# A change to a kernel

A Trainium2 kernel in Tile for eight cores. Each change is traced through the code before it is run; then its result is given, and at the end why.

## The inputs

From the reference program:

~~~python
D_MODEL = 1024
BATCH = 1
SEQ = 256
DEPTH = 2
HEAD_DIM = 64
MLA_HEADS = 6
MLA_NOPE = 64
MLA_ROPE = 32
MLA_V = 64
MLA_Q_RANK = 256
MLA_KV_RANK = 128
ROPE_THETA = 10000.0
MLA_Q_BLOCK = 128
MOBA_HEADS = 6
MOBA_BLOCK = 256
MOBA_TOPK = 3
MOBA_Q_CHUNK = 32
DIL_PATTERNS = ((128, 1), (512, 4), (2048, 16))
DIL_GROUP_HEADS = 4
DIL_HEADS = DIL_GROUP_HEADS * len(DIL_PATTERNS)
N_ALIBI = DIL_HEADS + MOBA_HEADS
N_BRANCHES = 3
D_FF = 2816
NORM_EPS = 1e-6
NEG_INF = -1e30
MLA_IN = MLA_Q_RANK + MLA_KV_RANK + MLA_ROPE
MOBA_IN = 3 * MOBA_HEADS * HEAD_DIM
DIL_IN = 3 * DIL_HEADS * HEAD_DIM
GATE_IN = N_BRANCHES * D_MODEL
IN_COLS = MLA_IN + MOBA_IN + DIL_IN + GATE_IN
MLA_OUT = MLA_HEADS * MLA_V
MOBA_OUT = MOBA_HEADS * HEAD_DIM
DIL_OUT = DIL_GROUP_HEADS * HEAD_DIM
kernel_name = 'hybrid_mla_moba_dilated_block'
_drawn_inputs = setup_float32
def setup_float32(seed: int = 0) -> dict:
    key = jax.random.key(0)
    ks = jax.random.split(key, 20)
    def nrm(k, shape, fan_in):
        return jax.random.normal(k, shape, jnp.float32) * (fan_in ** -0.5)
    def gain(k, shape):
        return 1.0 + 0.01 * jax.random.normal(k, shape, jnp.float32)
    return {
        'x': jax.random.normal(ks[0], (BATCH, SEQ, D_MODEL), jnp.float32),
        'ffn1_norm': gain(ks[1], (DEPTH, D_MODEL)),
        'ffn1_w_gate': nrm(ks[2], (DEPTH, D_MODEL, D_FF), D_MODEL),
        'ffn1_w_up': nrm(ks[3], (DEPTH, D_MODEL, D_FF), D_MODEL),
        'ffn1_w_down': nrm(ks[4], (DEPTH, D_FF, D_MODEL), D_FF),
        'mix_norm': gain(ks[5], (DEPTH, D_MODEL)),
        'w_in': nrm(ks[6], (DEPTH, D_MODEL, IN_COLS), D_MODEL),
        'q_norm': gain(ks[7], (DEPTH, MLA_Q_RANK)),
        'w_uq': nrm(ks[8], (DEPTH, MLA_Q_RANK, MLA_HEADS * (MLA_NOPE + MLA_ROPE)), MLA_Q_RANK),
        'kv_norm': gain(ks[9], (DEPTH, MLA_KV_RANK)),
        'w_ukv': nrm(ks[10], (DEPTH, MLA_KV_RANK, MLA_HEADS * (MLA_NOPE + MLA_V)), MLA_KV_RANK),
        'w_br_mla': nrm(ks[11], (DEPTH, MLA_OUT, D_MODEL), MLA_OUT),
        'w_br_moba': nrm(ks[12], (DEPTH, MOBA_OUT, D_MODEL), MOBA_OUT),
        'w_br_dil': nrm(ks[13], (DEPTH, DIL_OUT, D_MODEL), DIL_OUT),
        'w_out': nrm(ks[14], (DEPTH, D_MODEL, D_MODEL), D_MODEL),
        'ffn2_norm': gain(ks[15], (DEPTH, D_MODEL)),
        'ffn2_w_gate': nrm(ks[16], (DEPTH, D_MODEL, D_FF), D_MODEL),
        'ffn2_w_up': nrm(ks[17], (DEPTH, D_MODEL, D_FF), D_MODEL),
        'ffn2_w_down': nrm(ks[18], (DEPTH, D_FF, D_MODEL), D_FF),
        'final_norm': gain(ks[19], (D_MODEL,)),
    }
def setup_float32(seed=0):
    import zlib
    import numpy as np
    out = dict(_drawn_inputs(seed))
    spreads = {}
    factors = {'ffn1_norm': 8.0,
     'mix_norm': 8.0,
     'q_norm': 8.0,
     'kv_norm': 8.0,
     'ffn2_norm': 8.0,
     'final_norm': 5.682}
    for name, (base, spread) in spreads.items():
        noise = np.random.default_rng([zlib.crc32(name.encode()), seed]).standard_normal(out[name].shape)
        drawn = base * np.exp(spread * noise) if base else spread * noise
        out[name] = jnp.asarray(drawn.astype(out[name].dtype))
    for name, factor in factors.items():
        out[name] = (out[name] * factor).astype(out[name].dtype)
    return out
def setup_inputs():
    return {k: jnp.asarray(v).astype(jnp.bfloat16) for k, v in setup_float32(0).items()}
~~~

## The kernel

This version passes the check below. Parts that the changes do not touch are left out, as marked.

~~~python
import numpy as np
import ml_dtypes
import concourse.bass as bass
from concourse import mybir
F32 = mybir.dt.float32
F16 = mybir.dt.float16
BF = mybir.dt.bfloat16
I32 = mybir.dt.int32
A = mybir.AluOpType
AF = mybir.ActivationFunctionType
AX = mybir.AxisListType.X
NCORE = 8
GROUPS = [list(range(8))]
T = 128
# ... lines 15 to 20 stand in the diff
    return {
        "ffn1_w_gate": col, "ffn1_w_up": col, "ffn1_w_down": col,
        "ffn2_w_gate": col, "ffn2_w_up": col, "ffn2_w_down": col,
        "w_br_mla": col, "w_br_moba": col, "w_br_dil": col, "w_out": col,
    }
class Cols:
    def __init__(self):
        self.n = 0
        self.at = {}
    def add(self, name, width):
        self.at[name] = (self.n, self.n + width)
        self.n += width
def _tables():
    bf = ml_dtypes.bfloat16
    slopes = (2.0 ** (-8.0 * np.arange(1, 19, dtype=np.float32) / 18)).astype(np.float32)
# ... lines 36 to 47 stand in the diff
    offs = np.zeros((8, 16), np.int32)
    inv = 10000.0 ** (-np.arange(0, 32, 2, dtype=np.float32) / 32)
    ang = pos[:, None].astype(np.float32) * inv[None, :]
    cos, sin = np.cos(ang).T.astype(np.float32), np.sin(ang).T.astype(np.float32)
    cos, sin = np.concatenate([cos, cos]), np.concatenate([sin, sin])
    for r in range(8):
        B = lambda n: tb[r][:, cb.at[n][0]:cb.at[n][1]]
        Fl = lambda n: tf[r][:, cf.at[n][0]:cf.at[n][1]]
        mla = r in (4, 5)
        for u in range(3):
            ok = dist >= 0
            if mla:
                b = np.where(ok, 0.0, NEG)
            else:
                if r < 4:
                    s = slopes[u * 4 + r]
                    ok = [ok & (dist <= 128), ok & (dist % 4 == 0), ok & (dist % 16 == 0)][u]
                else:
                    s = slopes[12 + 3 * (r - 6) + u]
                b = np.where(ok, -s * dist, NEG)
            b = b.astype(np.float32)
            hi = b.astype(bf).astype(np.float32)
            lo = np.where(b > -1e29, b - hi, 0.0)
            B("bh0")[:, u * 128:(u + 1) * 128] = hi[:128, :128]
            B("bl0")[:, u * 128:(u + 1) * 128] = lo[:128, :128]
# ... lines 73 to 103 stand in the diff
        for u in range(3):
            for v in range(3):
# ... lines 106 to 117 stand in the diff
            k = [c + 768 for c in q]
            v = [c + 1536 for c in q]
        elif r >= 6:
            q = [M0 + (3 * (r - 6) + u) * 64 for u in range(3)]
            k = [c + 384 for c in q]
            v = [c + 768 for c in q]
        if mla:
# ... lines 125 to 128 left out
        offs[r, 9] = 288 * (r - 4) if mla else 0
        offs[r, 10] = 384 * (r - 4) if mla else 0
    return tb.astype(bf), tf, offs, cb.at, cf.at
def kernel(tc, ins, outs):
# ... lines 133 to 137 left out
    id_np = np.eye(128, dtype=np.float32)
    idb_d = nc.inline_tensor(id_np.astype(ml_dtypes.bfloat16), name="tabidb")
    idh_d = nc.inline_tensor(id_np.astype(np.float16), name="tabidh")
    from contextlib import ExitStack
    with ExitStack() as es:
        cpool = es.enter_context(tc.sbuf_pool(name="const", bufs=1))
# ... lines 144 to 153 stand in the diff
        def wdma(out, in_):
            i = nc.sync.dma_start(out=out, in_=in_)
            ins_ = i.ins
            if len(chain) >= 3:
                tc.add_manual_dep(ins_, chain[-3].name,
# ... lines 159 to 162 left out
        idb = cpool.tile([128, 128], BF, name="idb")
        idh = cpool.tile([128, 128], F16, name="idh")
        nrm = cpool.tile([128, 128], BF, name="nrm")
        tb = cpool.tile([128, tb_np.shape[2]], BF, name="tb")
        tf = cpool.tile([128, tf_np.shape[2]], F32, name="tf")
        ot_off = cpool.tile([1, 16], I32, name="ot")
        xin = [work.tile([128, 1024], BF, name=f"xin{s}", tag="out_t") for s in STREAMS]
        xo_in = cpool.tile([128, 2, 128], BF, name="xo_in")
        x3 = ins["x"][0].rearrange("(s p) d -> p s d", p=128)
        for s in STREAMS:
# ... lines 173 to 175 left out
        rows = {}
        n = 0
        for v in ("ffn1_norm", "mix_norm", "ffn2_norm", "final_norm", "q_norm", "kv_norm"):
            src = ins[v].rearrange("(c f) -> c f", f=128) if v == "final_norm" else ins[v].rearrange("l (c f) -> (l c) f", f=128)
            k = src.shape[0]
            nc.scalar.dma_start(out=nrm[n:n + k, :], in_=src)
            rows[v] = n
            n += k
        for i, v in enumerate(("ffn1_norm", "mix_norm", "ffn2_norm")):
            for l in range(2):
                rows[v, l] = i * 2 + l
        rows["final"] = 6
# ... lines 188 to 190 left out
        nc.scalar.dma_start(out=idh[:], in_=idh_d[:, :])
        W = [dict(), dict()]
        def load_ffn(l, f):
            wg = wpool.tile([128, 8, 352], BF, name="wg", tag="wg", bufs=3)
            wu = wpool.tile([128, 8, 352], BF, name="wu", tag="wu", bufs=3)
            wda = wpool.tile([128, 8, 2, 128], BF, name="wda", tag="wda", bufs=3)
            wdb = wpool.tile([96, 8, 128], BF, name="wdb", tag="wdb", bufs=3)
            g = ins[f"{f}_w_gate"][l].rearrange("(c p) d -> p c d", p=128)
# ... lines 199 to 204 stand in the diff
                wdma(wda[:, r:r + 4], d[r:r + 4, :256].rearrange("r (p c) d -> p r c d", c=2))
            wdma(wdb[:], d[:, 256:].rearrange("r p d -> p r d"))
            W[l][f] = (wg, wu, wda, wdb)
        def tbs(n):
            return tb[:, CB[n][0]:CB[n][1]]
        def tfs(n, p0=0, p1=128):
            return tf[p0:p1, CF[n][0]:CF[n][1]]
# ... lines 212 to 216 left out
        def load_tb():
            h = tb_np.shape[2] // 2
            wdma(tb[:, :h], tb_d[bass.ds(pid, 1)].rearrange("o p f -> (o p) f")[:, :h])
            wdma(tb[:, h:], tb_d[bass.ds(pid, 1)].rearrange("o p f -> (o p) f")[:, h:])
        def load_mix(l):
            w = {}
            w1 = wpool.tile([128, 8, 9, 64], BF, name="w1", tag="w1", bufs=2)
# ... lines 224 to 229 left out
            wuq = wpool.tile([128, 2, 288], BF, name="wuq", tag="wuq", bufs=2)
            wdma(wuq[:], ins["w_uq"][l].rearrange("(c p) d -> p c d", p=128)[:, :, bass.ds(offs[9], 288)])
            wkv = wpool.tile([128, 3, 128], BF, name="wkv", tag="wkv", bufs=2)
            wdma(wkv[:].rearrange("p u e -> p (u e)"), ins["w_ukv"][l][:, bass.ds(offs[10], 384)])
            if l == 0:
                load_tb()
            bra = wpool.tile([128, 8, 128], BF, name="bra", tag="bra", bufs=2)
            brb = wpool.tile([64, 8, 128], BF, name="brb", tag="brb", bufs=2)
# ... lines 238 to 245 left out
            wo = wpool.tile([128, 8, 128], BF, name="wo", tag="wo", bufs=2)
            wdma(wo[:], ins["w_out"][l].rearrange("(c p) d -> p c d", p=128))
            w.update(w1=w1, wgt=wgt, bra=bra, brb=brb, wo=wo, wuq=wuq, wkv=wkv)
            W[l]["mix"] = w
# ... lines 250 to 281 stand in the diff
        hrb = [rpool.tile([96, 8, T], F16, name=f"hrb{s}") for s in STREAMS]
        ara = [rpool.tile([128, 8, T], F16, name=f"ara{s}") for s in STREAMS]
# ... lines 284 to 291 stand in the diff
        nc.tensor.transpose(gps[:], nrm[:], idb[:])
        gT = cpool.tile([128, 128], F32, name="gT")
        nc.vector.tensor_copy(gT[:], gps[:])
        gsel = cpool.tile([128, 7, 8], F32, name="gsel")
        nc.vector.tensor_tensor(gsel[:], gT[:, :56].rearrange("p (v c) -> p v c", c=8),
                                tfs("one").unsqueeze(1).to_broadcast([128, 7, 8]), op=A.mult)
        gown = cpool.tile([128, 7], F32, name="gown")
        nc.vector.tensor_reduce(gown[:], gsel[:], axis=AX, op=A.add)
        load_tables()
        load_mix(0)
        load_ffn(0, "ffn2")
        load_ffn(1, "ffn1")
        load_mix(1)
        load_ffn(1, "ffn2")
        cc = es.enter_context(tc.collective(replica_groups=GROUPS, shared_outs=allr, sems=7 * 2 * 2 * 2))
        sem_i = [0]
        def bcast(dst, src, rep):
            sem = cc.sems[sem_i[0]]
# ... lines 310 to 483 stand in the diff
            m = work.tile([128, 3], F32, name="m")
# ... lines 485 to 493 stand in the diff
            nc.vector.tensor_tensor(mm[:], m[:].unsqueeze(1).to_broadcast([128, 3, 3]),
# ... lines 495 to 504 stand in the diff
            D = work.tile([128, 3], F32, name="D")
            nc.vector.tensor_reduce(D[:], dd[:], axis=AX, op=A.add)
# ... lines 507 to 513 stand in the diff
                for u in range(3):
                    nc.tensor.matmul(pt[:, u * T:(u + 1) * T], lhsT=p[:, u, kb * T:(kb + 1) * T], rhs=dg[:, u, :], start=True, stop=True)
                if kb == 0:
# ... lines 517 to 586 stand in the diff
                for c in range(4):
                    nc.tensor.transpose(xt[:, c * 128:(c + 1) * 128], X[s][:, hlf * 4 + c, :], idh[:])
                if hlf == 0:
                    nc.vector.tensor_scalar(ot[:, :512], xt[:], rs[:, 0:1], None, op0=A.mult)
                else:
                    nc.scalar.activation(ot[:, 512:], xt[:], AF.Copy, scale=rs[:, 0:1])
            nc.sync.dma_start(out=outs[0][0, s * T:(s + 1) * T, :], in_=ot[:])
~~~

## The check

Each version is built for the chip and then run in the instruction-level simulator with its race detector on. The run must end, and the outputs must be finite and agree with the reference within bounds. A version can fail by a data race, a semaphore race, a deadlock, NaN or inf, wrong values, a read of memory that it has not written, or a refusal by the build. The simulator fills memory that was never written with NaN and refuses most reads of bytes that still belong to an earlier tile. Tile gives a tile its slot at its first write; tiles of one tag take their slots in the order in which the code first writes them, while other ready work may be reordered; a deadlock over slots is found when the kernel is built.

## Change 1, to the kernel above

~~~diff
--- before.py
+++ after.py
@@ -15,6 +15,7 @@
 STREAMS = (0, 1)
 ALL8 = ("core_a", "core_b", "hbm")
 EPS = 1e-6
+ENGINES = {mybir.EngineType.PE, mybir.EngineType.Activation, mybir.EngineType.DVE}
 NEG = -1e30
 def input_shard_spec():
     col = (None, None, ALL8)
@@ -36,12 +37,11 @@
     pos = np.arange(256)
     dist = (pos[:, None] - pos[None, :]).astype(np.float32)
     cb = Cols()
-    for n, w in (("bh0", 384), ("bl0", 384), ("bh1", 768), ("bl1", 768), ("iq", 576), ("ik2", 288), ("ik3", 288),
-                 ("ik3r", 32), ("iv1", 192), ("iv4", 192), ("oq", 128), ("ok", 128)):
+    for n, w in (("bh0", 384), ("bl0", 384), ("bh1", 768), ("bl1", 768), ("iq", 384), ("ik2", 192), ("ik3", 64),
+                 ("ikr", 96), ("ikrr", 96), ("iv1", 192), ("iv4", 192), ("oq", 1), ("ok", 1)):
         cb.add(n, w)
     cf = Cols()
-    for n, w in (("fm", 1), ("fa", 1), ("epsz", 1), ("qs", 1), ("pen", 9), ("flag", 9), ("eps", 1), ("forty", 1), ("one", 8),
-                 ("cq", 256), ("sq", 256), ("ck", 256), ("sk", 256)):
+    for n, w in (("fm", 1), ("epsz", 2), ("qs", 1), ("pen", 9), ("flag", 9), ("one", 8), ("rope", 1024)):
         cf.add(n, w)
     tb = np.zeros((8, 128, cb.n), np.float32)
     tf = np.zeros((8, 128, cf.n), np.float32)
@@ -73,31 +73,30 @@
             B("bh1")[:, u * 256:(u + 1) * 256] = hi[128:]
             B("bl1")[:, u * 256:(u + 1) * 256] = lo[128:]
         i64 = np.arange(64)
-        i32 = np.arange(32)
         i16 = np.arange(16)
         if not mla:
-            iq = B("iq").reshape(128, 2, 3, 96)
+            iq = B("iq").reshape(128, 2, 3, 64)
             iq[i64, 0, 0, i64] = 1
             iq[64 + i64, 0, 1, i64] = 1
             iq[i64, 1, 2, i64] = 1
-            ik2 = B("ik2").reshape(128, 3, 96)
+            ik2 = B("ik2").reshape(128, 3, 64)
             ik2[i64, 0, i64] = 1
             ik2[64 + i64, 1, i64] = 1
-            ik3 = B("ik3").reshape(128, 3, 96)
-            ik3[i64, 2, i64] = 1
+            B("ik3")[i64, i64] = 1
             B("iv1")[64 + i64, 128 + i64] = 1
             B("iv4")[np.arange(128), np.arange(128)] = 1
         else:
-            ik3 = B("ik3").reshape(128, 3, 96)
-            for u in range(3):
-                ik3[i32, u, 64 + i32] = 1
-            B("ik3r")[16 + i16, i16] = -1
-            B("ik3r")[i16, 16 + i16] = 1
+            ikr = B("ikr").reshape(128, 3, 32)
+            ikrr = B("ikrr").reshape(128, 3, 32)
+            for u in range(3):
+                ikr[i16, u, i16] = 1
+                ikr[16 + i16, u, 16 + i16] = 1
+                ikrr[16 + i16, u, i16] = -1
+                ikrr[i16, u, 16 + i16] = 1
             B("oq")[:] = 1.0 / 256
             B("ok")[:] = 1.0 / 128
         Fl("one")[:, r] = 1.0
         Fl("fm")[:] = 1.0 if mla else 0.0
-        Fl("fa")[:] = 0.0 if mla else 1.0
         Fl("epsz")[:] = EPS if mla else 1.0
         Fl("qs")[:] = 96 ** -0.5 if mla else 0.125
         joint = r < 4
@@ -106,12 +105,16 @@
                 on = joint or u == v
                 Fl("pen")[:, u * 3 + v] = 0.0 if on else NEG
                 Fl("flag")[:, u * 3 + v] = 1.0 if on else 0.0
-        Fl("eps")[:] = EPS
-        Fl("forty")[:] = 40.0
-        Fl("cq")[64:96] = cos * np.float32(96 ** -0.5)
-        Fl("sq")[64:96] = sin * np.float32(96 ** -0.5)
-        Fl("ck")[64:96] = cos
-        Fl("sk")[64:96] = sin
+        if mla:
+            rope = Fl("rope").reshape(128, 2, 4, 128)
+            for u in range(3):
+                for st in range(2):
+                    cs, sn = cos[:, st * 128:(st + 1) * 128], sin[:, st * 128:(st + 1) * 128]
+                    p = slice(u * 32, u * 32 + 32)
+                    rope[p, st, 0] = cs * np.float32(96 ** -0.5)
+                    rope[p, st, 1] = sn * np.float32(96 ** -0.5)
+                    rope[p, st, 2] = cs
+                    rope[p, st, 3] = sn
         D0, M0 = 1568, 416
         if r < 4:
             q = [D0 + (g * 4 + r) * 64 for g in range(3)]
@@ -144,10 +147,17 @@
         wpool = es.enter_context(tc.sbuf_pool(name="w", bufs=1))
         rpool = es.enter_context(tc.sbuf_pool(name="recv", bufs=1))
         work = es.enter_context(tc.sbuf_pool(name="work", bufs=2))
-        pp = es.enter_context(tc.psum_pool(name="ps", bufs=8))
+        pp = es.enter_context(tc.psum_pool(name="ps", bufs=6))
+        es.enter_context(tc.manual_schedule(engines=ENGINES))
         def psum(name):
             return pp.tile([128, 512], F32, name=name, tag="b")
-        nc.scalar.preload_act_table_set("natural_log_exp_and_others")
+        sbank = [es.enter_context(tc.psum_pool(name=f"pss{i}", bufs=1)).tile([128, 512], F32, name=f"sb{i}") for i in range(2)]
+        scount = [0]
+        def small(name):
+            i = scount[0] % 4
+            scount[0] += 1
+            return sbank[1][:, i * 128:(i + 1) * 128]
+        nc.scalar.preload_act_table_set("exp_and_others")
         pid = nc.sync.partition_id()
         pid_a = nc.scalar.partition_id()
         chain = []
@@ -199,6 +209,7 @@
             u = ins[f"{f}_w_up"][l].rearrange("(c p) d -> p c d", p=128)
             for c in range(0, 8, 4):
                 wdma(wg[:, c:c + 4, :], g[:, c:c + 4, :])
+            for c in range(0, 8, 4):
                 wdma(wu[:, c:c + 4, :], u[:, c:c + 4, :])
             d = ins[f"{f}_w_down"][l].rearrange("(r j) d -> r j d", r=8)
             for r in range(0, 8, 4):
@@ -250,32 +261,39 @@
         def build_mix(l):
             w = W[l]["mix"]
             wuq, wkv = w["wuq"], w["wkv"]
-            mq = wpool.tile([128, 2, 3, 96], BF, name="mq", tag="mq", bufs=2)
-            mqr = wpool.tile([128, 2, 3, 32], BF, name="mqr", tag="mqr", bufs=2)
-            mk2 = wpool.tile([128, 3, 96], BF, name="mk2", tag="mk2", bufs=2)
-            mv2 = wpool.tile([128, 3, 64], BF, name="mv2", tag="mv2", bufs=2)
-            nc.vector.scalar_tensor_tensor(mq[:].rearrange("p c u e -> p (c u e)"), wuq[:].rearrange("p c e -> p (c e)"),
-                                           tfs("fm"), tbs("iq"), op0=A.mult, op1=A.add)
+            mq = wpool.tile([128, 2, 3, 64], F16, name="mq", tag="mq", bufs=2)
+            mqr = wpool.tile([128, 2, 3, 32], F16, name="mqr", tag="mqr", bufs=2)
+            mqrr = wpool.tile([128, 2, 3, 32], F16, name="mqrr", tag="mqrr", bufs=2)
+            mk2 = wpool.tile([128, 3, 64], F16, name="mk2", tag="mk2", bufs=2)
+            mv2 = wpool.tile([128, 3, 64], F16, name="mv2", tag="mv2", bufs=2)
+            G = wpool.tile([128, 3], F32, name="G", tag="G", bufs=2)
+            r = rows["q_norm"] + 2 * l
+            nc.vector.tensor_scalar(G[:, 0:2], gT[:, r:r + 2], tfs("fm"), None, op0=A.mult)
+            r = rows["kv_norm"] + l
+            nc.vector.tensor_scalar(G[:, 2:3], gT[:, r:r + 1], tfs("fm"), None, op0=A.mult)
+            iq = tbs("iq").rearrange("p (c u e) -> p c u e", c=2, u=3)
             for c in range(2):
-                nc.vector.tensor_scalar(mqr[:, c, :, 0:16], mq[:, c, :, 80:96], -1.0, None, op0=A.mult)
-                nc.vector.tensor_copy(mqr[:, c, :, 16:32], mq[:, c, :, 64:80])
-            nc.vector.tensor_copy(mk2[:].rearrange("p u e -> p (u e)"), tbs("ik2"))
-            nc.vector.scalar_tensor_tensor(mk2[:, :, 0:64], wkv[:, :, 0:64], tfs("fm"),
-                                           tbs("ik2").rearrange("p (u e) -> p u e", u=3)[:, :, 0:64],
-                                           op0=A.mult, op1=A.add)
-            nc.vector.tensor_scalar(mv2[:], wkv[:, :, 64:128], tfs("fm"), None, op0=A.mult)
-            G = wpool.tile([128, 3], F32, name="G", tag="G", bufs=2)
-            for c in range(3):
-                r = rows["q_norm"] + 2 * l + c if c < 2 else rows["kv_norm"] + l
-                nc.vector.scalar_tensor_tensor(G[:, c:c + 1], gT[:, r:r + 1], tfs("fm"), tfs("fa"), op0=A.mult, op1=A.add)
-            w.update(mq=mq, mqr=mqr, mk2=mk2, mv2=mv2, G=G)
+                wq = wuq[:, c, :].rearrange("p (u e) -> p u e", u=3)
+                nc.vector.scalar_tensor_tensor(mq[:, c], wq[:, :, 0:64], G[:, c:c + 1], iq[:, c], op0=A.mult, op1=A.add)
+                nc.vector.tensor_scalar(mqr[:, c], wq[:, :, 64:96], G[:, c:c + 1], None, op0=A.mult)
+            nc.vector.scalar_tensor_tensor(mk2[:], wkv[:, :, 0:64], G[:, 2:3],
+                                           tbs("ik2").rearrange("p (u e) -> p u e", u=3), op0=A.mult, op1=A.add)
+            nc.vector.tensor_scalar(mv2[:], wkv[:, :, 64:128], G[:, 2:3], None, op0=A.mult)
+            m6 = mqr[:].rearrange("p c u e -> p (c u) e")
+            r6 = mqrr[:].rearrange("p c u e -> p (c u) e")
+            nc.vector.tensor_scalar(r6[:, :, 0:16], m6[:, :, 16:32], -1.0, None, op0=A.mult)
+            nc.vector.tensor_copy(r6[:, :, 16:32], m6[:, :, 0:16])
+            w.update(mq=mq, mqr=mqr, mqrr=mqrr, mk2=mk2, mv2=mv2)
         onesb = cpool.tile([128, 128], BF, name="onesb")
         nc.vector.memset(onesb[:], 1.0)
-        ones8 = cpool.tile([8, 128], F32, name="ones8")
-        nc.vector.memset(ones8[:], 1.0)
-        epst = cpool.tile([128, 2], F32, name="epst")
-        nc.vector.memset(epst[:, 0:1], EPS)
-        nc.vector.memset(epst[:, 1:2], 40.0)
+        onesh = cpool.tile([128, 128], F16, name="onesh")
+        nc.vector.memset(onesh[:], 1.0)
+        ones8 = cpool.tile([8, 1], F32, name="ones8")
+        nc.vector.memset(ones8[:], 1.0 / 1024)
+        mhalf = cpool.tile([128, 2], F32, name="mhalf")
+        nc.vector.memset(mhalf[:], -0.5)
+        id8 = cpool.tile([128, 128], F16, name="id8")
+        id2 = cpool.tile([128, 128], F16, name="id2")
         xr = [[rpool.tile([128, 8, T], F16, name=f"xr{s}{i}") for i in range(2)] for s in STREAMS]
         sr = [[rpool.tile([8, T], F32, name=f"sr{s}{i}") for i in range(2)] for s in STREAMS]
         hra = [rpool.tile([128, 8, 2, T], F16, name=f"hra{s}") for s in STREAMS]
@@ -284,8 +302,10 @@
         arb = [rpool.tile([64, 8, T], F16, name=f"arb{s}") for s in STREAMS]
         mr = [rpool.tile([128, 8, T], F16, name=f"mr{s}") for s in STREAMS]
         allr = [t[:] for s in STREAMS for t in (*xr[s], *sr[s], hra[s], hrb[s], ara[s], arb[s], mr[s])]
-        xo = [cpool.tile([128, T], F32, name=f"xo{s}") for s in STREAMS]
-        KT = cpool.tile([96, 3, 256], F16, name="KT")
+        xhi = [cpool.tile([128, T], F16, name=f"xhi{s}") for s in STREAMS]
+        xlo = [cpool.tile([128, T], F16, name=f"xlo{s}") for s in STREAMS]
+        KN = cpool.tile([64, 3, 256], F16, name="KN")
+        KR = cpool.tile([96, 256], F16, name="KR")
         V = cpool.tile([128, 2, 192], F16, name="V")
         load_ffn(0, "ffn1")
         gps = pp.tile([128, 128], BF, name="gps", tag="b")
@@ -310,174 +330,210 @@
             sem_i[0] += 1
             inc = cc.remote_dma_broadcast_einops(dst, src, remote_sem=sem, repeat=rep)
             cc.wait_inc(sem, inc, acquire=[dst])
-        def rstd_row(ss_ap, scale, name):
-            ln = work.tile([128, T], F32, name=f"ln{name}", tag="lnr")
-            nc.scalar.activation(ln[:], ss_ap, AF.Ln, bias=epst[:, 0:1], scale=scale)
-            R = work.tile([128, T], F32, name=f"R{name}", tag="R", bufs=4)
-            nc.scalar.activation(R[:], ln[:], AF.Exp, scale=-0.5)
-            return R
+        warm = sbank[0][:, 256:384]
+        def keep_warm(n):
+            for _ in range(n):
+                nc.tensor.matmul(warm, lhsT=onesb[:], rhs=idb[:], start=True, stop=True)
         X = [None, None]
         R = [None, None]
+        rcol = [None, None]
+        def rstd_col(v, eps, k, name):
+            r = work.tile([128, k], F32, name=f"rc{name}", tag=f"rc{name}", bufs=4)
+            nc.vector.tensor_scalar(r[:], v, eps, None, op0=A.add)
+            nc.gpsimd.tensor_tensor(r[:], r[:], mhalf[:, :k], op=A.pow)
+            return r
+        def spread(col, P, tag, bufs):
+            dg = work.tile([128, 128], F16, name="dgr", tag="dgr", bufs=3)
+            nc.vector.tensor_scalar(dg[:], idh[:], col, None, op0=A.mult)
+            def finish():
+                o = small("sp")
+                nc.tensor.matmul(o[:P], lhsT=onesh[:, :P], rhs=dg[:], start=True, stop=True)
+                r = work.tile([P, T], F32, name=f"sp{tag}", tag=tag, bufs=bufs)
+                nc.scalar.copy(r[:], o[:P])
+                return r
+            return finish
+        def stats_col(s):
+            rt = small("rt")
+            nc.tensor.matmul(rt[:, 0:1], lhsT=ST[s][:], rhs=ones8[:], start=True, stop=True)
+            rcol[s] = rstd_col(rt[:, 0:1], EPS, 1, f"x{s}")
+        QRs = [cpool.tile([96, 3, T], F16, name=f"QR{s}") for s in STREAMS]
         for s in STREAMS:
+            nc.vector.memset(QRs[s][:], 0.0)
+        ST = [None, None]
+        xcount = [0, 0]
+        nc.vector.tensor_scalar(id8[:], idh[:], 0.125, None, op0=A.mult)
+        nc.vector.tensor_scalar(id2[:], idh[:], 2.0, None, op0=A.mult)
+        def init_x(s):
+            sqx = work.tile([128, 1024], BF, name="sqx", tag="sqx", bufs=1)
+            ssc = work.tile([128, 1], F32, name="ssc", tag="ssc")
+            nc.scalar.activation(sqx[:], xin[s][:], AF.Square, scale=1.0 / 32, accum_out=ssc[:])
+            rcol[s] = rstd_col(ssc[:], EPS, 1, f"x{s}")
             xg = xr[s][1]
-            sqx = work.tile([128, 8, T], BF, name="sqx", tag="sqx", bufs=1)
             for hlf in range(2):
                 xt = pp.tile([128, 4, T], BF, name="xt", tag="b")
                 for c in range(4):
                     nc.tensor.transpose(xt[:, c, :], xin[s][:, (hlf * 4 + c) * 128:(hlf * 4 + c + 1) * 128], idb[:])
-                nc.scalar.activation(sqx[:, hlf * 4:hlf * 4 + 4, :], xt[:], AF.Square)
                 nc.vector.tensor_tensor(xg[:, hlf * 4:hlf * 4 + 4, :], xt[:],
                                         gT[:, hlf * 4:hlf * 4 + 4].unsqueeze(2).to_broadcast([128, 4, T]), op=A.mult)
-            ss = psum("ss0")
-            for c in range(8):
-                nc.tensor.matmul(ss[:, :T], lhsT=onesb[:], rhs=sqx[:, c, :], start=c == 0, stop=c == 7)
-            R[s] = rstd_row(ss[:, :T], 1.0 / 1024, "i")
             X[s] = xg
             xp = pp.tile([128, T], BF, name="xp", tag="b")
             nc.tensor.transpose(xp[:], xo_in[:, s, :], idb[:])
-            nc.vector.tensor_copy(xo[s][:], xp[:])
-        xcount = [0, 0]
+            nc.vector.tensor_copy(xhi[s][:], xp[:])
+            nc.vector.memset(xlo[s][:], 0.0)
         def update_x(s, y, coef, grow):
-            nc.vector.scalar_tensor_tensor(xo[s][:], y, coef, xo[s][:], op0=A.mult, op1=A.add)
             xs = work.tile([128, T], F16, name="xs", tag="xs", bufs=4)
-            nc.vector.tensor_scalar(xs[:], xo[s][:], gown[:, grow:grow + 1], None, op0=A.mult)
+            nc.vector.tensor_scalar(xs[:], y[:], gown[:, grow:grow + 1], coef, op0=A.mult, op1=A.mult)
             sq = work.tile([128, T], BF, name="sqo", tag="sqo", bufs=4)
-            nc.scalar.activation(sq[:], xo[s][:], AF.Square)
+            nc.scalar.activation(sq[:], y[:], AF.Square, scale=coef)
             i = xcount[s] % 2
             xcount[s] += 1
             bcast(xr[s][i][:], xs[:], "R p f -> S p R f")
-            pst = psum("pst")
+            pst = small("pst")
             nc.tensor.matmul(pst[0:1, :T], lhsT=onesb[:, 0:1], rhs=sq[:], start=True, stop=True)
             st = work.tile([1, T], F32, name="st", tag="st", bufs=4)
             nc.scalar.copy(st[:], pst[0:1, :T])
             bcast(sr[s][i][:], st[:], "R p f -> S (R p) f")
             X[s] = xr[s][i]
-            return sr[s][i]
-        def recv_R(s, st):
-            ss = psum("ss")
-            nc.tensor.matmul(ss[:, :T], lhsT=ones8[:], rhs=st[:], start=True, stop=True)
-            R[s] = rstd_row(ss[:, :T], 1.0 / 1024, "r")
-        def sigmoid_of(a, shape, name):
-            t = work.tile(shape, F32, name=f"sg{name}", tag=f"sg{name}")
-            nc.scalar.activation(t[:], a, AF.Relu, bias=epst[:shape[0], 1:2])
-            nc.scalar.activation(t[:], t[:], AF.Exp, bias=epst[:shape[0], 1:2], scale=-1.0)
-            nc.scalar.activation(t[:], t[:], AF.Ln, bias=1.0)
-            nc.scalar.activation(t[:], t[:], AF.Exp, scale=-1.0)
-            return t
-        def ffn_up(l, f, s):
+            ST[s] = sr[s][i]
+            nc.scalar.activation(xhi[s][:], y[:], AF.Copy, scale=coef)
+            nc.vector.scalar_tensor_tensor(xlo[s][:], y[:], coef, xhi[s][:], op0=A.mult, op1=A.subtract)
+        def seed_y(s, ident):
+            y = sbank[0][:, s * T:(s + 1) * T]
+            nc.tensor.matmul(y[:], lhsT=ident[:], rhs=xhi[s][:], start=True, stop=False)
+            nc.tensor.matmul(y[:], lhsT=ident[:], rhs=xlo[s][:], start=False, stop=False)
+            return y
+        def ffn_up(l, f, s, first=False):
             wg, wu, wda, wdb = W[l][f]
             x = X[s]
+            pa, pu = psum("pa"), psum("pu")
+            def chunk(w, p, c):
+                lh = w[:, :, 0:256].rearrange("p k (j c) -> p k c j", c=2)[:, :, c, :] if c < 2 else w[:, :, 256:352]
+                for k in range(8):
+                    nc.tensor.matmul(p[:128 if c < 2 else 96, c * T:(c + 1) * T], lhsT=lh[:, k, :], rhs=x[:, k, :],
+                                     start=k == 0, stop=k == 7)
+            chunk(wg, pa, 0)
+            if not first:
+                stats_col(s)
+            mk = spread(rcol[s][:], 128, "R", 4)
+            chunk(wg, pa, 1)
+            chunk(wu, pu, 0)
+            R[s] = mk()
+            chunk(wu, pu, 1)
             for grp in range(2):
-                nch, P = (2, 128) if grp == 0 else (1, 96)
-                pa, pu = psum("pa"), psum("pu")
-                for w, p in ((wg, pa), (wu, pu)):
-                    for c in range(nch):
-                        for k in range(8):
-                            if grp == 0:
-                                lh = w[:, k, 0:256].rearrange("p (j c) -> p c j", c=2)[:, c, :]
-                            else:
-                                lh = w[:, k, 256:352]
-                            nc.tensor.matmul(p[:P, c * T:(c + 1) * T], lhsT=lh, rhs=x[:, k, :], start=k == 0, stop=k == 7)
+                nch, P, c0 = (2, 128, 0) if grp == 0 else (1, 96, 2)
+                if grp == 1:
+                    chunk(wg, pa, 2)
+                    chunk(wu, pu, 2)
                 Rb = R[s][:P].unsqueeze(1).to_broadcast([P, nch, T])
                 sh = [P, nch, T]
                 av = work.tile(sh, F32, name="av", tag=f"av{grp}")
-                nc.vector.tensor_tensor(av[:], pa[:P, :nch * T].rearrange("p (c t) -> p c t", c=nch), Rb, op=A.mult)
-                sg = sigmoid_of(av[:], sh, f"f{grp}")
-                uv = work.tile(sh, F32, name="uv", tag=f"uv{grp}")
-                nc.vector.tensor_tensor(uv[:], pu[:P, :nch * T].rearrange("p (c t) -> p c t", c=nch), Rb, op=A.mult)
-                nc.vector.scalar_tensor_tensor(uv[:], av[:], 0.0625, uv[:], op0=A.mult, op1=A.mult)
+                th = work.tile(sh, F32, name="th", tag=f"th{grp}")
+                ar = work.tile(sh, F32, name="ar", tag=f"ar{grp}")
                 h = work.tile(sh, F16, name="h", tag=f"h{grp}")
-                nc.vector.tensor_tensor(h[:], uv[:], sg[:], op=A.mult)
+                nc.vector.tensor_tensor(av[:], pa[:P, c0 * T:(c0 + nch) * T].rearrange("p (c t) -> p c t", c=nch), Rb, op=A.mult)
+                nc.scalar.activation(th[:], av[:], AF.Tanh, scale=0.5)
+                nc.vector.tensor_tensor(ar[:], av[:], Rb, op=A.mult)
+                nc.vector.scalar_tensor_tensor(ar[:], th[:], 1.0, ar[:], op0=A.add, op1=A.mult)
+                nc.vector.scalar_tensor_tensor(h[:], pu[:P, c0 * T:(c0 + nch) * T].rearrange("p (c t) -> p c t", c=nch),
+                                               1.0 / 32, ar[:], op0=A.mult, op1=A.mult)
                 if grp == 0:
                     bcast(hra[s][:], h[:], "R p c f -> S p R c f")
                 else:
                     bcast(hrb[s][:], h[:, 0, :], "R p f -> S p R f")
         def ffn_down(l, f, s, grow):
             wg, wu, wda, wdb = W[l][f]
-            y = psum("y")
+            y = seed_y(s, id8)
             for c in range(2):
                 for r in range(8):
-                    nc.tensor.matmul(y[:, :T], lhsT=wda[:, r, c, :], rhs=hra[s][:, r, c, :],
-                                     start=(c == 0 and r == 0), stop=False)
+                    nc.tensor.matmul(y[:], lhsT=wda[:, r, c, :], rhs=hra[s][:, r, c, :], start=False, stop=False)
             for r in range(8):
-                nc.tensor.matmul(y[:, :T], lhsT=wdb[:, r, :], rhs=hrb[s][:, r, :], start=False, stop=r == 7)
-            return update_x(s, y[:, :T], 8.0, grow)
+                nc.tensor.matmul(y[:], lhsT=wdb[:, r, :], rhs=hrb[s][:, r, :], start=False, stop=r == 7)
+            update_x(s, y, 8.0, grow)
+        st_ = [dict(), dict()]
         def mix_a(l, s):
             w = W[l]["mix"]
             x = X[s]
             w1 = w["w1"]
-            Rr = R[s]
             za, zb = psum("za"), psum("zb")
-            blocks = [(0, 2), (2, 2), (4, 2), (6, 1), (7, 2)]
-            for c, (b0, nb) in enumerate(blocks):
-                P = nb * 64
-                o = za[:P, c * T:(c + 1) * T] if c < 3 else zb[:P, (c - 3) * T:(c - 2) * T]
+            def chunk(c, b0):
+                o = za[:, c * T:(c + 1) * T] if c < 3 else zb[:, (c - 3) * T:(c - 2) * T]
                 for k in range(8):
-                    nc.tensor.matmul(o, lhsT=w1[:, k, b0:b0 + nb, :].rearrange("p b e -> p (b e)"), rhs=x[:, k, :], start=k == 0, stop=k == 7)
-            zr = work.tile([128, 3, T], F32, name="zr", tag="f3", bufs=2)
-            nc.vector.tensor_tensor(zr[:], za[:, :3 * T].rearrange("p (c t) -> p c t", c=3),
-                                    Rr[:].unsqueeze(1).to_broadcast([128, 3, T]), op=A.mult)
+                    nc.tensor.matmul(o, lhsT=w1[:, k, b0:b0 + 2, :].rearrange("p b e -> p (b e)"), rhs=x[:, k, :],
+                                     start=k == 0, stop=k == 7)
+            chunk(0, 0)
+            stats_col(s)
+            mk = spread(rcol[s][:], 128, "R", 4)
+            chunk(1, 2)
+            chunk(2, 4)
+            R[s] = mk()
+            yield
+            chunk(3, 6)
+            chunk(4, 7)
+            z = work.tile([128, 5, T], F16, name="z")
+            nc.vector.tensor_tensor(z[:, 0:3, :], za[:, :3 * T].rearrange("p (c t) -> p c t", c=3),
+                                    R[s][:].unsqueeze(1).to_broadcast([128, 3, T]), op=A.mult)
             sq = work.tile([128, 3, T], BF, name="zsq")
-            nc.scalar.activation(sq[:], zr[:], AF.Square)
-            z = work.tile([128, 5, T], F16, name="z")
-            nc.vector.tensor_tensor(z[:64, 3, :], zb[:64, 0:T], Rr[:64], op=A.mult)
-            nc.vector.tensor_tensor(z[:, 4, :], zb[:, T:2 * T], Rr[:], op=A.mult)
-            ss = psum("zss")
-            nc.tensor.matmul(ss[:, 0:T], lhsT=tbs("oq"), rhs=sq[:, 0, :], start=True, stop=False)
-            nc.tensor.matmul(ss[:, 0:T], lhsT=tbs("oq"), rhs=sq[:, 1, :], start=False, stop=True)
-            nc.tensor.matmul(ss[:, T:2 * T], lhsT=tbs("ok"), rhs=sq[:, 2, :], start=True, stop=True)
-            rz = work.tile([128, 2, T], F32, name="rz")
-            nc.scalar.activation(rz[:].rearrange("p c t -> p (c t)"), ss[:, :2 * T], AF.Ln, bias=tfs("epsz"))
-            nc.scalar.activation(rz[:], rz[:], AF.Exp, scale=-0.5)
-            for c in range(3):
-                nc.vector.scalar_tensor_tensor(z[:, c, :], zr[:, c, :], w["G"][:, c:c + 1], rz[:, 0 if c < 2 else 1, :],
-                                               op0=A.mult, op1=A.mult)
-            q, q2, kk, k2, vv = psum("q"), psum("q2"), psum("kk"), psum("k2"), psum("vv")
+            nc.scalar.activation(sq[:], z[:, 0:3, :], AF.Square)
+            nc.vector.tensor_tensor(z[:, 3:5, :], zb[:, :2 * T].rearrange("p (c t) -> p c t", c=2),
+                                    R[s][:].unsqueeze(1).to_broadcast([128, 2, T]), op=A.mult)
+            st_[s].update(z=z, sq=sq)
+        def mix_c(l, s):
+            w = W[l]["mix"]
+            z, sq = st_[s]["z"], st_[s]["sq"]
+            ts = slice(s * T, (s + 1) * T)
+            q, qr, kk, vv = psum("q"), psum("qr"), psum("kk"), psum("vv")
             for u in range(3):
                 for c in range(2):
-                    nc.tensor.matmul(q[:96, u * T:(u + 1) * T], lhsT=w["mq"][:, c, u, :], rhs=z[:, c, :], start=c == 0, stop=c == 1)
-            for u in range(3):
+                    nc.tensor.matmul(q[:64, u * T:(u + 1) * T], lhsT=w["mq"][:, c, u, :], rhs=z[:, c, :], start=c == 0, stop=c == 1)
+            zs = small("zs")
+            nc.tensor.matmul(zs[:, 0:1], lhsT=sq[:, 0, :], rhs=tbs("oq"), start=True, stop=False)
+            nc.tensor.matmul(zs[:, 0:1], lhsT=sq[:, 1, :], rhs=tbs("oq"), start=False, stop=True)
+            nc.tensor.matmul(zs[:, 1:2], lhsT=sq[:, 2, :], rhs=tbs("ok"), start=True, stop=True)
+            rr = work.tile([128, 2], F32, name="rr", tag="rr", bufs=4)
+            nc.vector.tensor_tensor(rr[:], zs[:, 0:2], tfs("epsz"), op=A.add)
+            nc.gpsimd.tensor_tensor(rr[:], rr[:], mhalf[:], op=A.pow)
+            QN = work.tile([64, 3, T], F16, name="QN")
+            nc.scalar.activation(QN[:].rearrange("p u t -> p (u t)"), q[:64, :3 * T], AF.Copy, scale=tfs("qs", 0, 64))
+            for i, m in enumerate((w["mqr"], w["mqrr"])):
                 for c in range(2):
-                    nc.tensor.matmul(q2[64:96, u * T:(u + 1) * T], lhsT=w["mqr"][:, c, u, :], rhs=z[:, c, :], start=c == 0, stop=c == 1)
-            ik3 = tbs("ik3").rearrange("p (u e) -> p u e", u=3)
-            for u in range(3):
-                nc.tensor.matmul(kk[:96, u * T:(u + 1) * T], lhsT=w["mk2"][:, u, :], rhs=z[:, 2, :], start=True, stop=False)
-                nc.tensor.matmul(kk[:96, u * T:(u + 1) * T], lhsT=ik3[:64, u, :], rhs=z[:64, 3, :], start=False, stop=True)
-            nc.tensor.matmul(k2[64:96, :T], lhsT=tbs("ik3r")[:64], rhs=z[:64, 3, :], start=True, stop=True)
+                    nc.tensor.matmul(qr[:96, i * T:(i + 1) * T], lhsT=m[:, c].rearrange("p u e -> p (u e)"), rhs=z[:, c, :],
+                                     start=c == 0, stop=c == 1)
+            for i, m in enumerate((tbs("ikr"), tbs("ikrr"))):
+                nc.tensor.matmul(qr[:96, (2 + i) * T:(3 + i) * T], lhsT=m[:64], rhs=z[:64, 3, :], start=True, stop=True)
+            rt = work.tile([96, 4, T], F32, name="ropet", tag="ropet", bufs=1)
+            QR = QRs[s]
+            nc.vector.tensor_tensor(rt[:].rearrange("p a t -> p (a t)"), qr[:96, :], tfs("rope", 0, 96)[:, s * 512:(s + 1) * 512], op=A.mult)
+            for u in range(3):
+                pu = slice(u * 32, u * 32 + 32)
+                nc.vector.tensor_tensor(QR[pu, u, :], rt[pu, 0, :], rt[pu, 1, :], op=A.add)
+            nc.vector.tensor_tensor(KR[:, ts], rt[:, 2, :], rt[:, 3, :], op=A.add)
+            for u in range(3):
+                o = kk[:64, u * T:(u + 1) * T]
+                nc.tensor.matmul(o, lhsT=w["mk2"][:, u, :], rhs=z[:, 2, :], start=True, stop=u < 2)
+                if u == 2:
+                    nc.tensor.matmul(o, lhsT=tbs("ik3")[:64], rhs=z[:64, 3, :], start=False, stop=True)
             nc.tensor.matmul(vv[:, :192], lhsT=z[:, 2, :], rhs=w["mv2"][:].rearrange("p u e -> p (u e)"), start=True, stop=False)
             nc.tensor.matmul(vv[:, :192], lhsT=z[:, 1, :], rhs=tbs("iv1"), start=False, stop=False)
             nc.tensor.matmul(vv[:, :192], lhsT=z[:, 4, :], rhs=tbs("iv4"), start=False, stop=True)
-            ts = slice(s * T, (s + 1) * T)
-            Q = work.tile([96, 3, T], F16, name="Q")
-            def rope(dst, src, rot, cn, sn):
-                t1 = work.tile([128, 3, T], F32, name="t1", tag="t1", bufs=1)
-                t2 = work.tile([128, 3, T], F32, name="t2", tag="t2", bufs=1)
-                nc.vector.tensor_tensor(t1[64:96], src[64:96, :3 * T].rearrange("p (u t) -> p u t", u=3),
-                                        tfs(cn, 64, 96)[:, ts].unsqueeze(1).to_broadcast([32, 3, T]), op=A.mult)
-                nr = 3 if rot is q2 else 1
-                nc.vector.tensor_tensor(t2[64:96, :nr], rot[64:96, :nr * T].rearrange("p (u t) -> p u t", u=nr),
-                                        tfs(sn, 64, 96)[:, ts].unsqueeze(1).to_broadcast([32, nr, T]), op=A.mult)
-                t2v = t2[64:96] if nr == 3 else t2[64:96, 0, :].unsqueeze(1).to_broadcast([32, 3, T])
-                nc.vector.tensor_tensor(dst, t1[64:96], t2v, op=A.add)
-            nc.scalar.activation(Q[0:64], q[:64, :3 * T].rearrange("p (u t) -> p u t", u=3), AF.Copy, scale=tfs("qs", 0, 64))
-            rope(Q[64:96], q, q2, "cq", "sq")
-            nc.scalar.copy(KT[0:64, :, ts], kk[:64, :3 * T].rearrange("p (u t) -> p u t", u=3))
-            rope(KT[64:96, :, ts], kk, k2, "ck", "sk")
-            nc.scalar.copy(V[:, s, :], vv[:, :192])
-            return Q
+            rks = spread(rr[:, 1:2], 64, "rks", 2)()
+            nc.vector.tensor_tensor(KN[:, :, ts], kk[:64, :3 * T].rearrange("p (u t) -> p u t", u=3),
+                                    rks[:].unsqueeze(1).to_broadcast([64, 3, T]), op=A.mult)
+            nc.scalar.activation(V[:, s, :], vv[:, :192], AF.Copy, scale=rr[:, 1:2])
+            st_[s].update(QN=QN, QR=QR, rr=rr)
         def mix_gates(l, s):
             w = W[l]["mix"]
             pg = psum("pg")
             for b in range(3):
                 for k in range(8):
                     nc.tensor.matmul(pg[:, b * T:(b + 1) * T], lhsT=w["wgt"][:, b, k, :], rhs=X[s][:, k, :], start=k == 0, stop=k == 7)
-            gv = work.tile([128, 3, T], F32, name="gv", tag="f3", bufs=2)
+            gv = work.tile([128, 3, T], F32, name="gv", tag="gv")
             nc.vector.tensor_tensor(gv[:], pg[:, :3 * T].rearrange("p (c t) -> p c t", c=3),
                                     R[s][:].unsqueeze(1).to_broadcast([128, 3, T]), op=A.mult)
-            return sigmoid_of(gv[:], [128, 3, T], "g")
-        def mix_att(l, s, Q):
+            nc.scalar.activation(gv[:], gv[:], AF.Tanh, scale=0.5)
+            st_[s]["g"] = gv
+        def mix_scores(l, s):
             Wd = T * (s + 1)
-            nb = s + 1
+            QN, QR, rr = st_[s]["QN"], st_[s]["QR"], st_[s]["rr"]
             bh = tbs(f"bh{s}").rearrange("p (u k) -> p u k", u=3)
             bl = tbs(f"bl{s}").rearrange("p (u k) -> p u k", u=3)
             sc = [psum("sc0"), psum("sc1")]
@@ -485,9 +541,10 @@
             def sl(u):
                 return sc[u // 2][:, (u % 2) * Wd:(u % 2) * Wd + Wd]
             for u in range(3):
-                nc.tensor.matmul(sl(u), lhsT=Q[:, u, :], rhs=KT[:, u, :Wd], start=True, stop=False)
-                nc.tensor.matmul(sl(u), lhsT=idb[:], rhs=bh[:, u, :], start=False, stop=False)
-                nc.tensor.matmul(sl(u), lhsT=idb[:], rhs=bl[:, u, :], start=False, stop=True)
+                nc.tensor.matmul(sl(u), lhsT=idb[:], rhs=bh[:, u, :], start=True, stop=False)
+                nc.tensor.matmul(sl(u), lhsT=idb[:], rhs=bl[:, u, :], start=False, stop=False)
+                nc.tensor.matmul(sl(u), lhsT=QR[:, u, :], rhs=KR[:, :Wd], start=False, stop=False)
+                nc.tensor.matmul(sl(u), lhsT=QN[:, u, :], rhs=KN[:, u, :Wd], start=False, stop=True)
             nc.vector.tensor_reduce(m[:, 0:2], sc[0][:, :2 * Wd].rearrange("p (u k) -> p u k", u=2), axis=AX, op=A.max)
             nc.vector.tensor_reduce(m[:, 2:3], sc[1][:, :Wd].rearrange("p (u k) -> p u k", u=1), axis=AX, op=A.max)
             mm = work.tile([128, 3, 3], F32, name="mm")
@@ -495,10 +552,12 @@
                                     tfs("pen").rearrange("p (u v) -> p u v", u=3), op=A.add)
             nm = work.tile([128, 3], F32, name="nm")
             nc.vector.tensor_reduce(nm[:], mm[:], axis=AX, op=A.max, negate=True)
+            nc.vector.tensor_scalar(nm[:], nm[:], rr[:, 0:1], None, op0=A.mult)
             p = work.tile([128, 3, 256], F16, name="p")
             den = work.tile([128, 3], F32, name="den")
             for u in range(3):
-                nc.scalar.activation(p[:, u, :Wd], sl(u), AF.Exp, bias=nm[:, u:u + 1], accum_out=den[:, u:u + 1])
+                nc.scalar.activation(p[:, u, :Wd], sl(u), AF.Exp, bias=nm[:, u:u + 1], scale=rr[:, 0:1], accum_out=den[:, u:u + 1])
+            yield
             dd = work.tile([128, 3, 3], F32, name="dd")
             nc.vector.tensor_tensor(dd[:], den[:].unsqueeze(1).to_broadcast([128, 3, 3]),
                                     tfs("flag").rearrange("p (u v) -> p u v", u=3), op=A.mult)
@@ -507,7 +566,11 @@
             nc.vector.reciprocal(D[:], D[:])
             dg = work.tile([128, 3, 128], F16, name="dg")
             for u in range(3):
-                nc.vector.tensor_scalar(dg[:, u, :], idb[:], D[:, u:u + 1], None, op0=A.mult)
+                nc.vector.tensor_scalar(dg[:, u, :], idh[:], D[:, u:u + 1], None, op0=A.mult)
+            st_[s].update(p=p, dg=dg)
+        def mix_pv(l, s):
+            nb = s + 1
+            p, dg = st_[s]["p"], st_[s]["dg"]
             pT = work.tile([128, 2, 3, T], F16, name="pT")
             for kb in range(nb):
                 pt = psum("pt")
@@ -517,70 +580,80 @@
                     nc.vector.tensor_copy(pT[:, kb].rearrange("p u t -> p (u t)"), pt[:, :3 * T])
                 else:
                     nc.scalar.copy(pT[:, kb].rearrange("p u t -> p (u t)"), pt[:, :3 * T])
-            o1, o2 = psum("o1"), psum("o2")
-            for u in range(3):
-                out = [o1[0:64, :T], o1[64:128, :T], o2[0:64, :T]][u]
+            yield
+            o = psum("o")
+            for u in range(3):
+                out = [o[0:64, :T], o[64:128, :T], o[0:64, T:2 * T]][u]
                 for kb in range(nb):
                     nc.tensor.matmul(out, lhsT=V[:, kb, u * 64:(u + 1) * 64], rhs=pT[:, kb, u, :], start=kb == 0, stop=kb == nb - 1)
             oa = work.tile([128, T], F16, name="oa")
             ob = work.tile([64, T], F16, name="ob")
-            nc.vector.tensor_copy(oa[:], o1[:, :T])
-            nc.scalar.copy(ob[:], o2[:64, :T])
+            nc.vector.tensor_copy(oa[:], o[:, :T])
+            nc.scalar.copy(ob[:], o[:64, T:2 * T])
             bcast(ara[s][:], oa[:], "R p f -> S p R f")
             bcast(arb[s][:], ob[:], "R p f -> S p R f")
-        def mix_br(l, s, sg):
+        def mix_br(l, s):
             w = W[l]["mix"]
             br = psum("br")
+            g = st_[s]["g"]
+            t = work.tile([128, 3, T], F32, name="brt", tag="brt")
+            mg = work.tile([128, T], F16, name="mg")
             for b, cores in ((0, (4, 5)), (1, (6, 7)), (2, (0, 1, 2, 3))):
                 o = br[:, b * T:(b + 1) * T]
                 for i, r in enumerate(cores):
                     nc.tensor.matmul(o, lhsT=w["bra"][:, r, :], rhs=ara[s][:, r, :], start=i == 0, stop=False)
                 for i, r in enumerate(cores):
                     nc.tensor.matmul(o, lhsT=w["brb"][:, r, :], rhs=arb[s][:, r, :], start=False, stop=i == len(cores) - 1)
-            t = work.tile([128, 3, T], F32, name="brt", tag="f3", bufs=2)
-            nc.vector.tensor_tensor(t[:], br[:, :3 * T].rearrange("p (c t) -> p c t", c=3), sg[:], op=A.mult)
-            nc.vector.tensor_tensor(t[:, 0, :], t[:, 0, :], t[:, 1, :], op=A.add)
-            mg = work.tile([128, T], F16, name="mg")
+                nc.vector.scalar_tensor_tensor(t[:, b, :], g[:, b, :], 1.0, o, op0=A.add, op1=A.mult)
+                if b == 1:
+                    nc.vector.tensor_tensor(t[:, 0, :], t[:, 0, :], t[:, 1, :], op=A.add)
             nc.vector.tensor_tensor(mg[:], t[:, 0, :], t[:, 2, :], op=A.add)
             bcast(mr[s][:], mg[:], "R p f -> S p R f")
         def mix_out(l, s, grow):
             w = W[l]["mix"]
-            y = psum("y")
+            y = seed_y(s, id2)
             for r in range(8):
-                nc.tensor.matmul(y[:, :T], lhsT=w["wo"][:, r, :], rhs=mr[s][:, r, :], start=r == 0, stop=r == 7)
-            return update_x(s, y[:, :T], 1.0, grow)
-        st = [None, None]
+                nc.tensor.matmul(y[:], lhsT=w["wo"][:, r, :], rhs=mr[s][:, r, :], start=False, stop=r == 7)
+            update_x(s, y, 0.5, grow)
+        def run(g):
+            for _ in g:
+                pass
+        for s in STREAMS:
+            init_x(s)
         for l in range(2):
-            if l:
-                for s in STREAMS:
-                    recv_R(s, st[s])
             for s in STREAMS:
-                ffn_up(l, "ffn1", s)
+                ffn_up(l, "ffn1", s, first=l == 0)
             build_mix(l)
             for s in STREAMS:
-                st[s] = ffn_down(l, "ffn1", s, rows["mix_norm", l])
-            Qs, sg = [None, None], [None, None]
+                ffn_down(l, "ffn1", s, rows["mix_norm", l])
+            a0, a1 = mix_a(l, 0), mix_a(l, 1)
+            run(a0)
+            next(a1)
+            mix_c(l, 0)
+            run(a1)
+            d0, d1 = mix_scores(l, 0), mix_scores(l, 1)
+            next(d0)
+            mix_c(l, 1)
+            run(d0)
+            mix_gates(l, 0)
+            e0, e1 = mix_pv(l, 0), mix_pv(l, 1)
+            next(e0)
+            next(d1)
+            run(e0)
+            mix_gates(l, 1)
+            run(d1)
+            run(e1)
             for s in STREAMS:
-                recv_R(s, st[s])
-                Qs[s] = mix_a(l, s)
-                mix_att(l, s, Qs[s])
+                mix_br(l, s)
             for s in STREAMS:
-                sg[s] = mix_gates(l, s)
+                mix_out(l, s, rows["ffn2_norm", l])
             for s in STREAMS:
-                mix_br(l, s, sg[s])
-            for s in STREAMS:
-                st[s] = mix_out(l, s, rows["ffn2_norm", l])
-            for s in STREAMS:
-                recv_R(s, st[s])
                 ffn_up(l, "ffn2", s)
             for s in STREAMS:
-                st[s] = ffn_down(l, "ffn2", s, rows["ffn1_norm", 1] if l == 0 else rows["final"])
+                ffn_down(l, "ffn2", s, rows["ffn1_norm", 1] if l == 0 else rows["final"])
         for s in STREAMS:
-            rt = psum("rt")
-            nc.tensor.matmul(rt[:, 0:1], lhsT=st[s][:], rhs=ones8[:, 0:1], start=True, stop=True)
-            rs = work.tile([128, 1], F32, name="rs")
-            nc.scalar.activation(rs[:], rt[:, 0:1], AF.Ln, bias=epst[:, 0:1], scale=1.0 / 1024)
-            nc.scalar.activation(rs[:], rs[:], AF.Exp, scale=-0.5)
+            stats_col(s)
+            rs = rcol[s]
             ot = work.tile([128, 1024], BF, name="out_t", tag="out_t")
             for hlf in range(2):
                 xt = pp.tile([128, 512], F16, name="xtf", tag="b")
~~~

### Trace

1. Hunks in order.
   - `ENGINES`: PE, Activation and DVE.
   - Tables: `iq`, `ik2`, `ik3` become 384, 192 and 64 wide; `ikr`, `ikrr` and a 1024-wide `rope` are new; `epsz` becomes 2 wide; `oq` and `ok` become 1 wide.
   - PSUM: `pp` drops to 6 bufs, `sbank` adds two banks, and `small` rotates four 128-column slices of `sbank[1]`. `manual_schedule` is entered and the activation set changes.
   - `load_ffn`: all wg loads come before the wu loads.
   - `build_mix`: gains fold into F16 weights.
   - Constants `onesh`, `ones8` [8,1], `mhalf`, `id8`, `id2`; `xo` becomes `xhi`/`xlo`; `KT` becomes `KN`/`KR`.
   - Statistics go through a column, a GpSimd pow and `spread`. Residuals are seeded through PE. Sigmoid becomes Tanh.
   - Mix phases are generators; scores and output are reordered.

2. Tables. `cb.n` is 2304+384+192+64+96+96+192+192+2 = 3522, and half is 1761. `ok` sits at element 3521, a 2-byte offset for bf16; the Trainium skill's SBUF page asks only for element alignment. `rope` is 2·4·128 = 1024 columns. `reshape` splits one strided axis, so it remains a view and the writes reach `tf`. Each `rope[p, st, 0]` is [32,128], matching `cos[:, st*128:...]`. Removed names `fa`, `eps`, `forty`, `cq` have no printed reader left; the bodies at lines 212 to 216 are omitted.

3. PSUM total: 6 + 1 + 1 = 8 banks, exactly the capacity. Every printed `pp.tile` carries `tag="b"`, including `gps`, `xt`, `xp` and `xtf`.

4. Can six slots jam when PE, ACT and DVE keep code order? First writes in the mix: za0, zb0, za1, q0, qr0, kk0, vv0, zb1. The first six fill slots 0 to 5. vv0 takes za0's slot, whose reader `z[:, 0:3, :]` stands in `run(a0)`. zb1 takes zb0's, whose reader also stands there. Then sc0 and sc1 need two of za1, q0, qr0; readers of all three precede them. `next(d0)` issues the Exps before its yield, so sc0 and sc1 are free before `mix_c(l, 1)`. Later, pt, sc0, sc1 overlap, then o, pg, pt, pt, o. Live tiles never exceed six, and each freed slot's reader is earlier in code. The question closes.

5. Work tags. `dgr` has 3 bufs; each `finish` runs in the same function as its `spread`, with at most one pending. `R` has 4: ffn1 s0, s1, mix s0, s1, then ffn2 s0 takes the first, whose last reads are in ffn1. `gv` has 2, held until `mix_br`. `rr` has 4. `ropet` has 1, and its readers on DVE precede the next write. `th`, `ar`, `p` and `z` have 2 for two streams.

6. Accumulation in shared banks. `seed_y(0)` starts cols 0:128 of `sbank[0]`, then 24 more matmuls close with `stop=r == 7`; only afterwards does `seed_y(1)` issue start=True. PE keeps code order here, so no open group loses its bits. `keep_warm` is never called in the printed lines. In `sbank[1]`, `zs` columns 0 and 1 are started in sequence, each closed first. A later start clears bits, not data, as the Trainium skill's PSUM page measures, so unread slices survive. In `o`, u=2 starts in quadrants 0 and 1 after u=0 has stopped.

7. Bank collisions. DVE copies `o[:, :T]` while ACT copies `o[:64, T:2 * T]`, one bank. Both are accesses of one tile, and Tile serialises same-bank accesses of two engines within a tensor. The same closes `br` (PE writes b=1 while DVE reads b=0), `pa` chunk 2 and the `small` slices.

8. FFN algebra: (1+tanh(a/2))·a·R·pu/32 = silu(a)·u/16, the old scale. y = 0.125x + down, times 8 gives x + 8·down. In the mix, `mg` carries twice the sigmoid sum, y = 2x + 2·out, and coefficient 0.5 restores x + out. `xlo` is y·coef minus the rounded `xhi`, so the residual keeps about 22 bits. Statistics: `scale=coef` squares the true x, and `ones8` holds 1/1024.

9. MLA algebra. Does the row scale also hit the mask? Exp uses `scale=rr[:, 0:1]`, and bias is 0 or -1e30 on MLA cores, so masked scores stay hugely negative; `nm` gets the same multiplier. On other cores `oq`=0 and `epsz`=1 make `rr` one, so ALiBi is unscaled. Keys take rr[:,1] through `spread`, V through its token partitions. k_rope comes from raw `z[:64, 3, :]`, without kv norm. QR is zero off its 32-row block, set by `memset(QRs[s][:], 0.0)`, so the K=96 product against three KR copies picks one head. Off MLA, `rope` and `fm` are zero, so QR and KR are zero.

10. Range in F16: gain 8 makes z about 8 and raw q about 64, with QN scaled to about 6. Far from 65504. F16 rounding of rstd in `spread` costs about 2^-11.

11. Operand legality. Each new DVE op has at most one PSUM input: `pu` with `ar`, `kk` with `rks`, `o` with `g`, `y` with `xhi`. QR writes start at 0, 32, 64 with both inputs in that quadrant. GpSimd pow touches only SBUF `r`, `rr`, `mhalf`; whether it accepts pow the Trainium skill does not say. Exp and Tanh share `exp_and_others`.

12. First reads: `z[:, 3:5, :]` is full because chunk 3 now uses blocks 6 and 7. KN, KR, V of stream 1 are written in `mix_c(l, 1)` before `next(d1)`. `xlo` is memset before the first seed. ST is first read in `mix_a`, after `update_x` set it; `first=l == 0` skips the earlier read.

13. Remote buffers. xr[s][0] is rewritten by the third update, whose y needs every core's ffn2 h. On each core that h follows `mix_gates`, the last reader, in PE order. sr[s][0] is read by `stats_col` before that h too. hra is reused only after every core's x arrived, which follows that core's y. Sends are 13·2·2 = 52, within 56 semaphores. All cores run one code order, and each send depends only on earlier items.

14. Weight waits: the fourth wg needs the first slot, released by layer 0's ffn1; mix1 loads precede it. `build_mix(1)` therefore cannot wait behind it. Table and scratch sizes shrink overall (4128 to 3522 columns in `tb`), so space is not strained.

15. No fault was found. The riskiest new access is the shared `sbank[0]` accumulation, closed by `stop=r == 7` before the next seed under kept PE order. The remaining doubt lies in GpSimd pow and `manual_schedule`, whose internals are unseen. The forecast is a pass.

Verdict before the run: it passes the check (chance of passing: 77 in 100).

### Result

The version passed the check.

## Why change 1 passed

A near version failed with a data race:

~~~text
concourse.bass_interp.WorkerRaceCondition: Worker process crashed during simulation: 1 (exit code 1), 2 (exit code 1), 3 (exit code 1), 4 (exit code 1), 5 (exit code 1), 6 (exit code 1), 7 (exit code 1), 8 (exit code 1)
[cut]
~~~

From that version to this one:

~~~diff
--- before.py
+++ after.py
@@ -357,4 +357,7 @@
             nc.tensor.matmul(rt[:, 0:1], lhsT=ST[s][:], rhs=ones8[:], start=True, stop=True)
             rcol[s] = rstd_col(rt[:, 0:1], EPS, 1, f"x{s}")
+        QRs = [cpool.tile([96, 3, T], F16, name=f"QR{s}") for s in STREAMS]
+        for s in STREAMS:
+            nc.vector.memset(QRs[s][:], 0.0)
         ST = [None, None]
         xcount = [0, 0]
@@ -499,7 +502,9 @@
                 nc.tensor.matmul(qr[:96, (2 + i) * T:(3 + i) * T], lhsT=m[:64], rhs=z[:64, 3, :], start=True, stop=True)
             rt = work.tile([96, 4, T], F32, name="ropet", tag="ropet", bufs=1)
-            QR = work.tile([96, T], F16, name="QR")
+            QR = QRs[s]
             nc.vector.tensor_tensor(rt[:].rearrange("p a t -> p (a t)"), qr[:96, :], tfs("rope", 0, 96)[:, s * 512:(s + 1) * 512], op=A.mult)
-            nc.vector.tensor_tensor(QR[:], rt[:, 0, :], rt[:, 1, :], op=A.add)
+            for u in range(3):
+                pu = slice(u * 32, u * 32 + 32)
+                nc.vector.tensor_tensor(QR[pu, u, :], rt[pu, 0, :], rt[pu, 1, :], op=A.add)
             nc.vector.tensor_tensor(KR[:, ts], rt[:, 2, :], rt[:, 3, :], op=A.add)
             for u in range(3):
@@ -539,5 +544,5 @@
                 nc.tensor.matmul(sl(u), lhsT=idb[:], rhs=bh[:, u, :], start=True, stop=False)
                 nc.tensor.matmul(sl(u), lhsT=idb[:], rhs=bl[:, u, :], start=False, stop=False)
-                nc.tensor.matmul(sl(u), lhsT=QR[u * 32:u * 32 + 32, :], rhs=KR[u * 32:u * 32 + 32, :Wd], start=False, stop=False)
+                nc.tensor.matmul(sl(u), lhsT=QR[:, u, :], rhs=KR[:, :Wd], start=False, stop=False)
                 nc.tensor.matmul(sl(u), lhsT=QN[:, u, :], rhs=KN[:, u, :Wd], start=False, stop=True)
             nc.vector.tensor_reduce(m[:, 0:2], sc[0][:, :2 * Wd].rearrange("p (u k) -> p u k", u=2), axis=AX, op=A.max)
~~~

The most breakable place is the rope-score matmul in `mix_scores`. The near version read `QR[u * 32:u * 32 + 32, :]` against `KR[u * 32:u * 32 + 32, :Wd]`, so row tiles 0, 32 and 64 accumulated into the score banks beside matmuls starting at row 0.

Likely pair, since the message names none: the rope matmul at u=0 uses rows 0 to 31, and the rope matmul at u=1 uses rows 32 to 63. These rows are disjoint, and both write `sc[0]`.

The deciding rule is in the Trainium skill's PSUM page: different row tiles cannot access one bank at the same time, and software must keep them apart. Tile leaves two TensorE instructions in queue order, which does not suffice across row tiles.

The passing version uses `QR[:, u, :]` with `KR[:, :Wd]`. Every operand pair now starts at partition 0 and the row groups overlap. The memset of `QRs` and the three 32-row block writes leave zeros off head u, so the 96-row product keeps its value.

On trn2 the page measured error 1004 or wrong sums for row tiles of one tiling mode, as these two 32-row matmuls are.

The trace in hindsight. The cause that the near run exposes was missed: step 9 says the zeros mean the product "picks one head", which is right, but takes them only as algebra, and steps 6 and 7 check open groups and two-engine collisions without asking about row tiles. Step 15 names `sbank[0]` as riskiest instead.

Recounted: 3522 columns in `tb`, 8 banks, 24 matmuls after the seed, 52 sends of 56 semaphores. Step 11 left the GpSimd pow open and step 15 `manual_schedule`; the result settles both for the build and the simulator, not for the chip. Step 2 noted unseen lines 212 to 216.

To carry over. When a matmul's operands are sliced by partition, list the row groups of the TensorE writes of one tiling mode to the same PSUM bank and quadrant, not only of neighbouring ones; disjoint row groups there are not made safe by queue order.
